# A change to a kernel

A Trainium2 kernel in raw Bass. Each change is traced through the code before it is run; then its result is given, and at the end why.

## The inputs

From the reference program:

~~~python
D_MODEL = 1024
BATCH = 1
SEQ = 512
DEPTH = 2
EPS = 1e-6
A_WIDTH = 256
A_GROUPS = 4
A_GROUP_DIM = A_WIDTH // A_GROUPS
A_CHUNK = 128
MLA_HEADS = 8
Q_LORA = 384
KV_LORA = 256
QK_NOPE = 64
QK_ROPE = 32
V_DIM = 64
QK_DIM = QK_NOPE + QK_ROPE
ROPE_THETA = 10000.0
Q_BLOCK = 128
POOL_WINDOWS = (2, 4, 8, 16)
C_WIDTH = 256
C_GROUP = C_WIDTH // len(POOL_WINDOWS)
N_BRANCH = 3
SPLITS = (A_WIDTH, 2 * A_WIDTH, 2 * A_WIDTH + Q_LORA, 2 * A_WIDTH + Q_LORA + KV_LORA,
          2 * A_WIDTH + Q_LORA + KV_LORA + QK_ROPE,
          2 * A_WIDTH + Q_LORA + KV_LORA + QK_ROPE + C_WIDTH)
IN_COLS = SPLITS[-1] + N_BRANCH * D_MODEL
PEER_HEADS = 8
N_KEYS = 128
N_EXPERTS = N_KEYS * N_KEYS
PEER_DKEY = 256
PEER_HALF = PEER_DKEY // 2
PEER_TOPK = 16
PEER_BLOCK = 128
kernel_name = "hybrid_gated_mixers_peer_trunk"
_drawn_inputs = setup_inputs
def setup_inputs(seed: int = 0) -> dict:
    key = jax.random.key(seed)
    ks = jax.random.split(key, 24)
    f32 = jnp.float32
    nrm = lambda k, shape, s: jax.random.normal(k, shape, f32) * s
    L, D = DEPTH, D_MODEL
    x = nrm(ks[0], (BATCH, SEQ, D), 1.0)
    c = nrm(ks[1], (BATCH, D), 1.0)
    offs = jax.random.randint(ks[2], (BATCH, 1), 0, 4096, dtype=jnp.int32)
    positions = (offs + jnp.arange(SEQ, dtype=jnp.int32)[None, :]).astype(jnp.int32)
    return {
        "x": x,
        "c": c,
        "positions": positions,
        "w_mod": nrm(ks[3], (L, D, 6 * D), 0.5 * D ** -0.5),
        "b_mod": nrm(ks[4], (L, 6 * D), 0.02),
        "w_in": nrm(ks[5], (L, D, IN_COLS), D ** -0.5),
        "w_s": nrm(ks[6], (L, A_GROUPS, A_CHUNK, A_CHUNK), A_CHUNK ** -0.5),
        "b_s": 1.0 + nrm(ks[7], (L, A_GROUPS, A_CHUNK), 0.02),
        "q_norm": 1.0 + nrm(ks[8], (L, Q_LORA), 0.02),
        "w_uq": nrm(ks[9], (L, Q_LORA, MLA_HEADS * QK_DIM), Q_LORA ** -0.5),
        "kv_norm": 1.0 + nrm(ks[10], (L, KV_LORA), 0.02),
        "w_ukv": nrm(ks[11], (L, KV_LORA, MLA_HEADS * (QK_NOPE + V_DIM)), KV_LORA ** -0.5),
        "w_pool": nrm(ks[12], (L, len(POOL_WINDOWS), C_GROUP, C_GROUP), C_GROUP ** -0.5),
        "pool_scale": 1.0 + nrm(ks[13], (L, C_WIDTH), 0.02),
        "w_a": nrm(ks[14], (L, A_WIDTH, D), A_WIDTH ** -0.5),
        "w_b": nrm(ks[15], (L, MLA_HEADS * V_DIM, D), (MLA_HEADS * V_DIM) ** -0.5),
        "w_c": nrm(ks[16], (L, C_WIDTH, D), C_WIDTH ** -0.5),
        "w_o": nrm(ks[17], (L, D, D), D ** -0.5),
        "w_pq": nrm(ks[18], (L, D, PEER_HEADS * PEER_DKEY), D ** -0.5),
        "sub_keys": nrm(ks[19], (L, PEER_HEADS, 2, N_KEYS, PEER_HALF), PEER_HALF ** -0.5),
        "u_tab": nrm(ks[20], (L, N_EXPERTS, D), D ** -0.5),
        "v_tab": nrm(ks[21], (L, N_EXPERTS, D), 0.5),
        "final_norm": 1.0 + nrm(ks[22], (D,), 0.02),
    }
def setup_inputs(seed=0):
    import zlib
    import numpy as np
    out = dict(_drawn_inputs(seed))
    spreads = {}
    factors = {'b_s': 7.287, 'q_norm': 8.0, 'kv_norm': 8.0, 'pool_scale': 6.129, 'final_norm': 2.831}
    for name, (base, spread) in spreads.items():
        noise = np.random.default_rng([zlib.crc32(name.encode()), seed]).standard_normal(out[name].shape)
        drawn = base * np.exp(spread * noise) if base else spread * noise
        out[name] = __import__('jax').numpy.asarray(drawn.astype(out[name].dtype))
    for name, factor in factors.items():
        out[name] = (out[name] * factor).astype(out[name].dtype)
    return out
~~~

## The kernel

This version passes the check below. Parts that the changes do not touch are left out, as marked.

~~~python
from concourse import bass, mybir
from concourse.alu_op_type import AluOpType as ALU
import numpy as np
ACT = mybir.ActivationFunctionType
AX = mybir.AxisListType.X
F32 = mybir.dt.float32
F32R = mybir.dt.float32r
I32 = mybir.dt.int32
U32 = mybir.dt.uint32
BF16 = mybir.dt.bfloat16
ds = bass.ds
P = 128
DEPTH = 2
D = 1024
KC = D // P
S = 512
TT = S // P
EPS = 1e-6
HEADS, NOPE, ROPE, VD = 8, 64, 32, 64
QK = NOPE + ROPE
HALF = ROPE // 2
Q_LORA, KV_LORA = 384, 256
# ... lines 23 to 28 stand in the diff
SD = DB * P
# ... lines 30 to 36 stand in the diff
QT = 4
QUADS = P // QT
N_MOD = 6 * KC
MOD_FIRST = 2 * KC
N_MODX = N_MOD - MOD_FIRST
N_IN = 36
# ... lines 43 to 63 stand in the diff
def order_of_panels():
    order = []
# ... lines 66 to 77 left out
def mixer_steps():
# ... lines 79 to 101 left out
    for two in ((("ya", 0), ("ya", 1)), (("ya", 2), ("ya", 3)), (("win", 0), ("win", 1)),
                (("pool", 0), ("pool", 1)), (("win", 2), ("win", 3)), (("pool", 2), ("pool", 3))):
# ... lines 104 to 121 left out
                steps.append(("y", rounded))
                rounded += 1
# ... lines 124 to 136 stand in the diff
assert QUADS_AT + PER_QUAD * QUADS == P
MADE_AT = {}
# ... lines 139 to 141 left out
MOD_AT = {30 + 6 * i: i for i in range(MOD_FIRST)}
Y_ORDER = (0, 1, 6, 7, 2, 3, 4, 5)
# ... lines 144 to 171 stand in the diff
    top_of = [nc.sbuf_base + -nc.sbuf_base % 32]
    def sb(name, shape, dt=F32, at=None):
        size = (2 if dt == BF16 else 4) * int(np.prod(shape[1:]))
        size += -size % 32
        off = top_of[0] if at is None else at
        if at is None:
            top_of[0] += size
        return nc.alloc_sbuf_tensor_at(name, shape, dt, offset=off)
    x_sb = sb("x_sb", [P, KC, S])
    mov_at = top_of[0]
    mov = sb("mov", [P, 2, KC, S], F32R)
# ... lines 183 to 188 left out
    fin = sb("fin", [P, KC])
    ident = sb("ident", [P, P])
# ... lines 191 to 201 stand in the diff
    pscale = sb("pscale", [P, 2])
    bn6 = sb("bn6", [P, TT, 6])
# ... lines 204 to 243 left out
    assert top_of[0] <= nc.sbuf_usable_end, top_of[0]
    top_of[0] = free
    hst = sb("hst", [P, 2, SD])
    topv = sb("topv", [P, TT, PH, TOPK])
    sel1 = sb("sel1", [P, TT, PH, TOPK])
# ... lines 249 to 257 stand in the diff
    htok_at = top_of[0]
    htok = sb("htok", [P, D])
    urow = sb("urow", [P, UR, D])
    act_in = sb("act_in", [P, SLOTS])
    aw = sb("aw", [P, SLOTS])
# ... lines 263 to 274 left out
    topc = sb("topc", [P, TT, TOPK])
# ... lines 276 to 280 left out
    top_of[0] = pick_at
# ... lines 282 to 287 left out
    top_of[0] = pick_at
# ... lines 289 to 303 left out
    ps = nc.alloc_psum_tensor("ps", [P, 8, S], F32)
    sem = nc.alloc_semaphore
# ... lines 306 to 312 left out
    c_ready, identr_made = sem("c_ready"), sem("identr_made")
# ... lines 314 to 317 left out
    t_ready, t_hi, mov_ready = sem("t_ready"), sem("t_hi"), sem("mov_ready")
# ... lines 319 to 329 left out
    gate_in = [sem(f"gate_in{i}") for i in range(6)]
    merged, merged_hi, merged_lo = sem("merged"), sem("merged_hi"), sem("merged_lo")
# ... lines 332 to 337 stand in the diff
        sem("htok_turned"), sem("htok_ready"), sem("idu_ready"), sem("idv_ready"))
    u_in = [sem(f"u_in{i}") for i in range(UR)]
    v_in = [sem(f"v_in{i}") for i in range(VR)]
    dot_done, aw_gelu, aw_ready, aw_turned = sem("dot_done"), sem("aw_gelu"), sem("aw_ready"), sem("aw_turned")
# ... lines 342 to 346 left out
    stage_out = [sem("stage_out0"), sem("stage_out1")]
# ... lines 348 to 352 left out
    dve_step, setup_step = sem("dve_step"), sem("setup_step")
    def raw_n(m):
        return RAW_OF[("m", m)] if m < M_T else N_HEAD + m - M_T
    def wait_raw(eng, l, m, more=0):
        n = raw_n(m)
        eng.wait_ge(raw_in[n % RAW], l * (16 * RAW_USES) + more * (16 // RAW) + 16 * (n // RAW + 1))
# ... lines 359 to 368 left out
    def gemm(pe, l, m, src=mov, more=0, more_half=0, rows=None, chunks=range(KC), cols=S):
# ... lines 370 to 372 left out
        for k in chunks:
# ... lines 374 to 378 left out
            mm = nc.tensor.matmul(o, w[:, 1, k], src[:, 0, k, :cols], start=False, stop=(k == KC - 1))
# ... lines 380 to 388 left out
    def sum_squares(pe, l, q, bank, first, last):
        pe.wait_ge(sq_ready, l * SQ_ALL + q + 1)
        mm = nc.tensor.matmul(ps[:, bank], ones[:], sq[:, q % 2], start=first, stop=last)
# ... lines 392 to 405 left out
    def settle(eng):
        eng.nop(nofuse=True)
# ... lines 408 to 473 left out
    def _(pool):
        pool.dma_start(c_act[:], c.to_broadcast([P, D])).then_inc(c_in, 16)
        pool.dma_start(pos_i[:], pos).then_inc(start_in, 16)
        pool.dma_start(frq[:], freq).then_inc(start_in, 16)
        pool.dma_start(fin[:], fin_gain).then_inc(start_in, 16)
        pool.dma_start(x_sb[:], xT).then_inc(x_in, 16)
# ... lines 480 to 485 stand in the diff
        nc.gpsimd.affine_select(out=ident[:], in_=ident[:], compare_op=ALU.not_equal, fill=1.0, base=0,
                                pattern=[[1, P]], channel_multiplier=-1)
        nc.gpsimd.affine_select(out=causal[:], in_=causal[:], compare_op=ALU.is_ge, fill=-1.0e30, base=0,
                                pattern=[[-1, P]], channel_multiplier=1)
        nc.gpsimd.iota(iota[:], [[1, P]], base=0, channel_multiplier=0,
                       allow_small_or_imprecise_dtypes=True).then_inc(consts_made, 1)
        pool.wait_ge(consts_made, 2)
        for half in range(2):
            pool.dma_start(g_d[half, 0:1, 0, :16], ones[0:1, :16]).then_inc(stage_out[half], 16)
        for l in range(DEPTH):
            pool.wait_ge(rope_made, 1)
# ... lines 497 to 499 left out
            pool.dma_start(pscale[:], one(pool_scale)).then_inc(params_in, 16)
            pool.dma_start(wpl[:].rearrange("p a b -> p (a b)"), one(w_pool)).then_inc(params_in, 16)
            pool.wait_ge(mov_ready, l * (3 * KC) + 2)
# ... lines 503 to 508 stand in the diff
                    settle(pool)
                    pool.dma_start(wsT[:].rearrange("p a b -> p (a b)"), one(w_sT)).then_inc(mid_in, 16)
                    pool.dma_start(bsb[:].rearrange("p a b -> p (a b)"),
                                   b_s[ds(l, 1)].to_broadcast([P, 4 * P])).then_inc(mid_in, 16)
# ... lines 513 to 532 left out
            def load_g(n):
                settle(pool)
                pool.dma_start(gt[:, n % 2].rearrange("p b a t -> p (b a t)"),
                               g_d[n].rearrange("p b x -> p (b x)")).then_inc(gt_in[n % 2], 16)
# ... lines 537 to 543 left out
            def gather_u(k):
                pool.wait_ge(dot_done, l * SLOTS + k + 1)
                settle(pool)
                pool.indirect_dma_start(urow[:, k % UR], None, u_rows,
                                        bass.IndirectOffsetOnAxis(idu[:, k:k + 1], 0)).then_inc(u_in[k % UR], 16)
            def gather_v(q):
                pool.wait_ge(quad_done, l * QUADS + q + 1)
                for j in range(QT):
                    slot = q % 2 * QT + j
# ... lines 553 to 589 stand in the diff
                pool.wait_ge(w_made, l * P + j + 1)
                if j + 4 < P:
                    load_h(j + 4)
                if j % AG == AG - 1 and j // AG + 2 < P // AG:
                    load_g(j // AG + 2)
# ... lines 595 to 598 left out
                if j == DOTS_V:
                    gather_v(0)
                    gather_v(1)
                    pool.wait_ge(dot_done, UR + l * SLOTS + SLOTS)
# ... lines 603 to 610 left out
    def _(pe):
        pe.wait_ge(consts_made, 2)
        pe.wait_ge(identr_made, 1)
        with pe.Fori(0, DEPTH) as l:
# ... lines 615 to 619 left out
            for kind, i in STEPS:
# ... lines 621 to 626 left out
                elif kind == "flip":
                    pe.wait_ge(*banked(FLIPPED[i], l))
                    pe.wait_ge(flip_used, 1 + l * N_FLIP + i)
                    for t in range(TT):
                        mm = nc.tensor.transpose(ps[:, 7, t * P:(t + 1) * P],
# ... lines 632 to 637 left out
                elif kind == "proj":
# ... lines 639 to 645 left out
                    w, ks, first, width = (uq, 3, 0, HEADS * QK) if i < TT else (ukv, 2, 3, HEADS * (NOPE + VD))
                    for c0 in range(0, width, S):
                        c1 = min(c0 + S, width)
                        for k in range(ks):
                            mm = nc.tensor.matmul(flat[:, c0:c1], lat[:, first + k, t * P:(t + 1) * P],
# ... lines 651 to 675 left out
                elif kind == "win":
# ... lines 677 to 681 left out
                    for n in range(TT):
                        o = ps[r0:r0 + 64, 4 + i % 2, n * P:(n + 1) * P]
                        mm = nc.tensor.matmul(o, zp[:, n, i * 64:(i + 1) * 64], band[:, i if n else 8 + i],
                                              start=True, stop=(n == 0))
                        if n:
                            mm = nc.tensor.matmul(o, zp[:, n - 1, i * 64:(i + 1) * 64], band[:, 4 + i],
                                                  start=False, stop=True)
                    mm.then_inc(side_ready, 1)
                elif kind == "pool":
# ... lines 691 to 694 left out
                    mm = nc.tensor.matmul(ps[r0:r0 + 64, 4 + i % 2], wpl[r0:r0 + 64, i // 2],
# ... lines 696 to 708 left out
                elif kind == "pt":
# ... lines 710 to 713 left out
                    for j in range(t + 1):
                        mm = nc.tensor.transpose(ps[:, 4 + i % 2, j * P:(j + 1) * P],
                                                 pr[:, i % 2, j * P:(j + 1) * P], ident[:])
                    mm.then_inc(pt_ready, 1)
                elif kind == "pv":
                    two, t = divmod(i, TT)
# ... lines 720 to 722 left out
                    for j in range(t + 1):
                        for b in range(2):
                            h = 2 * two + b
                            mm = nc.tensor.matmul(ps[64 * b:64 * b + 64, 6 + two % 2, t * P:(t + 1) * P],
# ... lines 727 to 733 left out
            for i in range(KC):
# ... lines 735 to 738 left out
                for n, k in enumerate(Y_ORDER):
                    if i == 0:
                        pe.wait_ge(mov_ready, l * 3 * KC + KC + n + 1)
                    b = (0, 0, 1, 1, 1, 1, 2, 2)[k]
                    first, last = k in (0, 2, 6), k in (1, 5, 7)
# ... lines 744 to 746 left out
                    mm = nc.tensor.matmul(o, w[:, 1, k], mov[:, 0, k], start=False, stop=last)
                mm.then_inc(gemm_done, 1)
            for i in range(KC):
                gemm(pe, l, M_WO + i, src=mrg, rows=(merged_lo, l * KC) if i == 0 else None)
                if i == 1:
                    pe.wait_ge(merged, l * KC + KC)
# ... lines 753 to 765 stand in the diff
                            pe.wait_ge(keys_in, l * 16 + 16)
                        pe.wait_ge(*banked(m - 2, l, two * (2 + T_U)))
                        pe.wait_ge(score_used, 1 + l * 2 * PH + two * 4 + (2 * h + side))
                        for t in range(TT):
                            mm = nc.tensor.matmul(ps[:, 2 + side, t * P:(t + 1) * P],
                                                  qh[:, side, t * P:(t + 1) * P],
# ... lines 772 to 801 stand in the diff
                        gemm(pe, l, M_G + jj, more=b * (2 * BLK_U), more_half=b * BLK_U, cols=SD)
                        pe.wait_ge(hot2_ready, l * N_G + b * (2 * BLK_U) + jj + 1)
                        pe.wait_ge(hot_ready, l * N_G + b * (2 * BLK_U) + jj + 1)
                        pe.wait_ge(stage_ready, 2 + l * N_G + b * (2 * BLK_U) + jj - 1)
                        for t in range(GT):
                            mm = nc.tensor.matmul(ps[:, 4 + 2 * (jj % 2) + t // 4, t % 4 * P:(t % 4 + 1) * P],
                                                  hot2[:, jj % 2, t], hotg[:, jj % 2, t], start=True, stop=True)
                        mm.then_inc(gmm_done, 1)
            experts(M_R2, REST // 4)
            pe.wait_ge(sel_act, l + 1)
            pe.wait_ge(stage_ready, 2 + l * N_G + N_G)
            def weigh(at, j, first=False, last=False):
                pe.wait_ge(lo_done, 1 + l * M_ALL + at + (M_V + j + 1))
                pe.wait_ge(w_ready, l * P + at + (j + 1))
                w = whl[:, (M_V + j) % RING]
                for half in range(2):
                    hi, lo = (w[:, b, 4 * half:4 * half + 4].rearrange("p k c -> p (k c)") for b in range(2))
                    for t in (1, 2, 0):
# ... lines 820 to 825 left out
                        mm = nc.tensor.matmul(o, glo, hi, start=False, stop=last)
# ... lines 827 to 829 left out
            def quad(it, s, first=False, last=False):
# ... lines 831 to 833 left out
                for half in range(2):
                    for j in range(QT):
                        mm = nc.tensor.matmul(ps[32 * j:32 * j + 32, 6 + half], wzs[:, s % 2, j],
# ... lines 837 to 861 left out
            for c in range(KC):
# ... lines 863 to 866 left out
                for t in range(TT):
                    mm = nc.tensor.transpose(ps[:, bank, t * P:(t + 1) * P], otok[:, t, c * P:(c + 1) * P], ident[:])
# ... lines 869 to 873 left out
    def _(act):
# ... lines 875 to 899 left out
        for l in range(DEPTH):
# ... lines 901 to 985 left out
            for i in range(KC):
# ... lines 987 to 990 left out
                nc.scalar.copy(mrg[:, 0, i], ytmp[:, i % 2]).then_inc(merged_hi, 1)
# ... lines 992 to 997 left out
            def post_u(a, m):
# ... lines 999 to 1003 left out
                settle(act)
                act.dma_start(h_d[a], hst[:, a % 2]).then_inc(h_out[a % 2], 16)
            for h in range(PH):
# ... lines 1007 to 1022 stand in the diff
                    one = hotg[:, e % 2, t]
                    ins = nc.scalar.activation(one, one, ACT.Copy, scale=gT[:, e * GT + t:e * GT + t + 1])
                ins.then_inc(hot_ready, 1)
            for n in range(REST):
                split_hi(act, l, M_R1 + n + LEAD)
                if n == REST - 1:
                    act.wait_ge(sel_dve, l + 1)
                    scale_hot(0)
# ... lines 1031 to 1038 stand in the diff
                    scale_hot(e + 1)
                post_u(A_G + e, M_G + e)
# ... lines 1041 to 1047 stand in the diff
                               ).then_inc(stage_ready, 1)
            def weight_hi(j):
# ... lines 1050 to 1052 left out
                nc.scalar.copy(wgthl[:, j % 2, 0], wgt[:, j % 2]).then_inc(w_hi, 1)
# ... lines 1054 to 1058 left out
            for j in range(P):
# ... lines 1060 to 1063 left out
                if j == AW_AT:
                    act.wait_ge(dot_done, UR + l * SLOTS + SLOTS)
                    nc.scalar.activation(aw[:], act_in[:], ACT.Gelu_apprx_tanh).then_inc(aw_gelu, 1)
            for half in range(2):
                for t in (2, 0):
                    if (half, t) == (1, 0):
                        act.wait_ge(gemm_done, 1 + l * M_ALL + M_ALL)
                    else:
                        act.wait_ge(v_done, l * (2 * DB - 1) + half * DB + (3, None, 2)[t])
                    nc.scalar.copy(otok[:, t, half * S:(half + 1) * S], ps[:, 2 * t + half]).then_inc(otok_act, 1)
        for q in range(KC):
            act.wait_ge(x_added, DEPTH * KC + q + 1)
            square(act, DEPTH, q, x_sb[:, q])
# ... lines 1077 to 1083 stand in the diff
        def first_columns(start, stop):
            for i in range(start, stop):
# ... lines 1086 to 1092 stand in the diff
        setup.link(last)
        magic, tau = 12582912.0, 2 * np.pi
        parts = [6.28125, 0.0019340515136718750]
        parts.append(tau - sum(parts))
        setup.link(nc.vector.tensor_scalar(turns[:], ang[:], 1.0 / tau, magic, ALU.mult, ALU.add))
# ... lines 1098 to 1108 left out
        def norm_h(l, which):
# ... lines 1110 to 1112 left out
            for c in range(KC + 1):
                if c < KC:
                    if c >= 2:
                        dve.wait_ge(mov_ready, l * 3 * KC + (0, 2 * KC)[which] + c - 1)
                    nc.vector.scalar_tensor_tensor(ht[:, c % 2], x_sb[:, c], mod[:, sc + c:sc + c + 1], root[:],
                                                   ALU.mult, ALU.mult).then_inc(t_ready, 1)
                if c:
                    n = which * KC + c - 1
                    dve.wait_ge(t_hi, l * 2 * KC + n + 1)
                    nc.vector.scalar_tensor_tensor(mov[:, 1, c - 1], ht[:, (c - 1) % 2],
                                                   mod[:, sh + c - 1:sh + c], mov[:, 0, c - 1].bitcast(F32),
                                                   ALU.add, ALU.subtract).then_inc(mov_ready, 1)
# ... lines 1125 to 1131 stand in the diff
            norm_h(l, 0)
            for kind, i in STEPS:
# ... lines 1134 to 1264 left out
            for i in range(KC):
# ... lines 1266 to 1274 left out
                for b in range(3):
                    last = nc.vector.scalar_tensor_tensor(
# ... lines 1277 to 1337 left out
            def pairs2():
                settle(dve)
                for t in range(TT):
                    last = nc.vector.max(topc[:, t, 8:], cand2[:, t])
                chain.link(last)
                settle(dve)
                for t in range(TT):
# ... lines 1345 to 1351 stand in the diff
            def key_of(h, side):
                e3 = eq[:].rearrange("p t k r -> p (t k) r")
                chain.link(nc.vector.tensor_tensor(
                    e3, abf[:, side].rearrange("p t k -> p (t k)").unsqueeze(2).to_broadcast([P, TT * TOPK, TOPK]),
                    iota[:, :TOPK].unsqueeze(1).to_broadcast([P, TT * TOPK, TOPK]), ALU.is_equal))
# ... lines 1357 to 1367 stand in the diff
                    if j == 3:
# ... lines 1369 to 1375 left out
                    if j == 7:
# ... lines 1377 to 1405 stand in the diff
                dve.wait_ge(gmm_done, 2 + l * N_G + e - 1)
                nc.vector.tensor_tensor(hotg[:, e % 2], eight(sel1T[:, e * GT:(e + 1) * GT]), io, ALU.is_equal
                                        ).then_inc(hot1_ready, 1)
                nc.vector.tensor_tensor(hot2[:, e % 2], eight(sel2T[:, e * GT:(e + 1) * GT]), io, ALU.is_equal
                                        ).then_inc(hot2_ready, 1)
            for n in range(REST):
                if n >= 2:
# ... lines 1413 to 1423 stand in the diff
                                            lbase[:], None, ALU.add).then_inc(idv_ready, 1)
                dots(n)
            for e in range(N_G):
                if e + 1 < N_G:
# ... lines 1428 to 1430 left out
            def weight(j):
# ... lines 1432 to 1436 left out
                nc.vector.tensor_tensor(wgt[:, j % 2].rearrange("p (b t) -> p b t", t=TB),
                                        hin[:, j % 4].rearrange("p (b t) -> p b t", t=TB),
                                        gt[:, j // 4 % 2, :, j % 4], ALU.mult).then_inc(w_made, 1)
# ... lines 1440 to 1477 left out
            for half in range(2):
                dve.wait_ge(v_done, l * (2 * DB - 1) + half * DB + 1)
                nc.vector.tensor_copy(otok[:, 1, half * S:(half + 1) * S], ps[:, 2 + half]).then_inc(otok_dve, 1)
                dve.wait_ge(quad_done, 2 + l * QUADS + QUADS)
                nc.vector.tensor_copy(otok[:, DB, half * S:(half + 1) * S], ps[:, 6 + half]).then_inc(otok_dve, 1)
            chain.link(nc.vector.tensor_scalar(lbase[:], lbase[:], float(N_EXP), None, ALU.add))
            for c in range(KC):
                dve.wait_ge(otok_turned, l * KC + c + 1)
# ... lines 1486 to 1495 stand in the diff
            nc.vector.scalar_tensor_tensor(x_sb[:, c], x_sb[:, c], fin[:, c:c + 1], root[:], ALU.mult, ALU.mult
# ... lines 1497 to 1516 left out
def kernel(**inputs):
# ... lines 1518 to 1523 left out
    at = np.cumsum([0, 256, 256, Q_LORA, KV_LORA, ROPE, 256, 3 * D])
# ... lines 1525 to 1527 left out
    host = {
# ... lines 1529 to 1550 left out
        "v_tab": a["v_tab"].reshape(L * P, P, D),
        "fin_gain": _columns(a["final_norm"]),
    }
    nc = bacc.Bacc("TRN2", target_bir_lowering=False, num_devices=1)
# ... lines 1555 to 1561 stand in the diff
~~~

## The check

Each version is built for the chip and then run in the instruction-level simulator with its race detector on. The run must end, and the outputs must be finite and agree with the reference within bounds. A version can fail by a data race, a semaphore race, a deadlock, NaN or inf, wrong values, a read of memory that it has not written, or a refusal by the build. The simulator fills memory that was never written with NaN and refuses most reads of bytes that still belong to an earlier tile.

## Change 1, to the kernel above

~~~diff
--- before.py
+++ after.py
@@ -23,6 +23,7 @@
 WINDOWS = (2, 4, 8, 16)
 SCALE = 1.0 / float(np.sqrt(QK))
 NEG = -3.0e38
+MAGIC = 12582912.0
 PH, TOPK, NKEYS = 8, 16, 128
 TB = 32
 DB = 3
@@ -30,7 +31,7 @@
 NTB = SD // TB
 AG = 4
 GT = 8
-N_G = SD // GT
+N_G = (DB - 1) * P // GT
 SLOTS = PH * TOPK
 N_EXP = NKEYS * NKEYS
 UR, VR = 6, 8
@@ -43,21 +44,24 @@
 P_KR, P_ZV, P_ZU, P_ZP, P_GATE = 5, 6, 8, 10, 12
 FLIPPED = (P_KR, P_ZV, P_ZV + 1, P_ZP, P_ZP + 1)
 N_FLIP = len(FLIPPED)
-T_U = 8
+T_U = 10
 N_T = PH * (2 + T_U)
 REST = 8
 BLK_U = 4
+OH = SD - P
+TS = DB - 1
+N_OH = OH // TB
 M_ABC = N_IN
 M_WO = M_ABC + KC
 M_T = M_WO + KC
 M_R1 = M_T + N_T
 M_G = M_R1 + REST
-M_R2 = M_G + NTB * BLK_U
+M_R2 = M_G + N_G
 M_V = M_R2 + REST
 M_ALL = M_V + P
 A_R1 = PH * T_U
 A_G = A_R1 + REST
-A_R2 = A_G + NTB * BLK_U
+A_R2 = A_G + N_G
 N_BANKED = M_V // 2
 RAW, RING = 4, 4
 LEAD = 2
@@ -124,13 +128,16 @@
     steps.append(("y", rounded))
     assert p == N_IN and rounded == KC - 1
     return steps
-LATE_U = 2 * REST + NTB * BLK_U
-DOTS_V = 24
+LATE_U = 2 * REST + N_G
+DOTS_H = (0, 0, 0, 0, 0, 0, 0, 0, 0, 1, 1, 2)
+DOTS_A = sum(DOTS_H) * (PH - 1)
+DOTS_V = 21
 DOTS = [0, 0] + [2] * (REST - 2) + [1, 2] * (N_G // 2) + [2] * (REST - 2) + [0, 0] + [1, 1, 2] * (DOTS_V // 3)
+assert len(DOTS_H) == 2 + T_U
 def unit(u):
     return u // 8 * 2 + u % 2, u // 2 % TT
 def dots_by(p):
-    return sum(DOTS[:p + 1])
+    return DOTS_A + sum(DOTS[:p + 1])
 assert dots_by(LATE_U + DOTS_V - 1) == SLOTS
 SEL_AT = 5
 AW_AT, QUADS_AT, PER_QUAD = 25, 32, 3
@@ -144,28 +151,14 @@
 STEPS = mixer_steps()
 HALVED = {i for kind, i in STEPS if kind == "half"}
 class Chain:
-    def __init__(self, eng, sem, per_layer):
-        self.eng, self.sem, self.per_layer = eng, sem, per_layer
-        self.layer, self.base, self.n = 0, 0, 0
-    def start(self, layer):
-        self.layer, self.base, self.n = layer * self.per_layer, 0, 0
-    def mark(self, ins):
+    def __init__(self, eng, sem):
+        self.eng, self.sem, self.n = eng, sem, 0
+    def link(self, ins):
         ins.then_inc(self.sem, 1)
         self.n += 1
-    def wait(self):
-        self.eng.wait_ge(self.sem, self.layer + self.base + self.n)
-    def link(self, ins):
-        self.mark(ins)
-        self.wait()
-    def enter(self, i, count):
-        self.outer, self.inner, self.count = self.base, self.n, count
-        self.base, self.n = i * count + (self.base + self.n), 0
-    def leave(self, times):
-        assert self.n == self.count, (self.n, self.count)
-        self.base, self.n = self.outer, self.inner + times * self.count
-DVE_CHAIN = 266
+        self.eng.wait_ge(self.sem, self.n)
 def build_trunk(nc, xT, c, pos, freq, bands, w_mod, b_mod, w_in, w_sT, b_s, qkv_gain, w_uq, w_ukv,
-                w_pool, pool_scale, w_abc, w_o, w_pq, keysT, uT_tab, u_rows, v_tab, fin_gain, out, dve_chain):
+                w_pool, pool_scale, w_abc, w_o, w_pq, keysT, uT_tab, u_rows, v_tab, fin_gain, out):
     gate_d = nc.dram_tensor("gate_spill", [3 * KC, P, S], F32, kind="Internal").ap()
     h_d = nc.dram_tensor("expert_spill", [P, P, SD], F32, kind="Internal").ap()
     g_d = nc.dram_tensor("weight_spill", [P // AG, P, NTB, AG * TB], F32, kind="Internal").ap()
@@ -191,11 +184,14 @@
     identr = sb("identr", [P, P], F32R)
     lbase = sb("lbase", [P, 1])
     ones = sb("ones", [P, P])
+    causal_at = top_of[0]
     causal = sb("causal", [P, P])
+    zero = sb("zero", [P, P], at=causal_at)
     ident16 = sb("ident16", [P, P], BF16)
     causal16 = sb("causal16", [P, P], BF16)
     iota = sb("iota", [P, P])
     eps = sb("eps", [P, 1])
+    tokat = sb("tokat", [P, 1])
     cos = sb("cos", [P, TT, HALF])
     sin = sb("sin", [P, TT, HALF])
     gain = sb("gain", [P, 5])
@@ -249,9 +245,11 @@
     sel2 = sb("sel2", [P, TT, PH, TOPK])
     den = sb("den", [P, TT * PH])
     dinv = sb("dinv", [P, TT * PH])
-    sel1T = sb("sel1T", [P, S])
-    sel2T = sb("sel2T", [P, S])
-    gT = sb("gT", [P, SD])
+    sel1T = sb("sel1T", [P, SD])
+    sel2T = sb("sel2T", [P, SD])
+    gT = sb("gT", [P, OH])
+    place = sb("place", [P, 3, TOPK])
+    idg = sb("idg", [P, SLOTS], U32)
     idf = sb("idf", [P, 2, P])
     idu = sb("idu", [P, SLOTS], U32)
     idv = sb("idv", [P, QUADS, QT], U32)
@@ -332,6 +330,7 @@
     score_ready, score_used = sem("score_ready"), sem("score_used")
     h_out = [sem("h_out0"), sem("h_out1")]
     g_sub, g_exp, g_norm = sem("g_sub"), sem("g_exp"), sem("g_norm")
+    idg_ready, sc_out, zero_out, zero_made = sem("idg_ready"), sem("sc_out"), sem("zero_out"), sem("zero_made")
     sel_turned, sel_act, sel_dve = sem("sel_turned"), sem("sel_act"), sem("sel_dve")
     hot1_ready, hot2_ready = sem("hot1_ready"), sem("hot2_ready")
     htok_turned, htok_ready, idu_ready, idv_ready = (
@@ -480,6 +479,9 @@
         nc.gpsimd.memset(ones[:], 1.0)
         nc.gpsimd.memset(eps[:], EPS)
         nc.gpsimd.memset(lbase[:], 0.0)
+        for q in range(P // TB):
+            nc.gpsimd.iota(tokat[q * TB:(q + 1) * TB], [[1, 1]], base=(N_OH + q) * AG * TB, channel_multiplier=1,
+                           allow_small_or_imprecise_dtypes=True)
         nc.gpsimd.memset(causal[:], 0.0)
         nc.gpsimd.memset(ident[:], 0.0).then_inc(consts_made, 1)
         pool.wait_ge(consts_made, 1)
@@ -503,6 +505,13 @@
             settle(pool)
             pool.dma_start(uq[:].rearrange("p a b -> p (a b)"), one(w_uq)).then_inc(params_in, 16)
             pool.dma_start(ukv[:].rearrange("p a b -> p (a b)"), one(w_ukv)).then_inc(params_in, 16)
+            if l == 0:
+                pool.wait_ge(identr_made, 1)
+                nc.gpsimd.memset(zero[:], 0.0).then_inc(zero_made, 1)
+                pool.wait_ge(zero_made, 1)
+            for b in range(N_OH, NTB):
+                pool.dma_start(g_d[:, :, b].rearrange("a p x -> p a x"),
+                               zero[:].unsqueeze(1).to_broadcast([P, P // AG, P])).then_inc(zero_out, 16)
             for j in range(3 * KC):
                 if j == 0:
                     pool.wait_ge(proj_ready, l * 2 * TT + 2 * TT)
@@ -553,37 +562,56 @@
                     settle(pool)
                     pool.indirect_dma_start(vrow[:, slot], None, v_tab.rearrange("a p d -> (a p) d"),
                                             bass.IndirectOffsetOnAxis(idv[:, q, j:j + 1], 0)).then_inc(v_in[slot], 16)
-            pool.wait_ge(idu_ready, l + 1)
-            for k in range(UR):
-                gather_u(k)
+            def scatter(h):
+                pool.wait_ge(idg_ready, l * PH + h + 1)
+                pool.wait_ge(g_norm, l * PH + h + 1)
+                pool.wait_ge(sc_out, l * (16 * SLOTS) + 16 * TOPK * h)
+                for k in range(h * TOPK, (h + 1) * TOPK):
+                    settle(pool)
+                    pool.indirect_dma_start(g_d.rearrange("a p b (x o) -> (a p b x) o", o=1),
+                                            bass.IndirectOffsetOnAxis(idg[:, k:k + 1], 0),
+                                            topv[:, TS].rearrange("p h k -> p (h k)")[:, k:k + 1], None,
+                                            compute_op=ALU.add).then_inc(sc_out, 16)
+            pool.wait_ge(zero_out, (l + 1) * (16 * (NTB - N_OH)))
+            for h in range(PH):
+                pool.wait_ge(idu_ready, l * PH + h + 1)
+                if h == 0:
+                    for k in range(UR):
+                        gather_u(k)
+                scatter(h)
+                if h + 1 < PH:
+                    for k in range(h * sum(DOTS_H), (h + 1) * sum(DOTS_H)):
+                        gather_u(k + UR)
             for n in range(LATE_U):
-                for k in range(dots_by(n - 1) if n else 0, dots_by(n)):
+                for k in range(dots_by(n - 1) if n else DOTS_A, dots_by(n)):
                     if k + UR < SLOTS:
                         gather_u(k + UR)
                 b = n - REST
-                if 0 <= b < NTB * BLK_U and b % BLK_U == BLK_U - 1:
+                if b == 0:
+                    pool.wait_ge(sc_out, (l + 1) * (16 * SLOTS))
+                if 0 <= b < N_G and b % BLK_U == BLK_U - 1:
                     b //= BLK_U
                     pool.wait_ge(stage_ready, 2 + l * N_G + b * BLK_U + BLK_U)
                     settle(pool)
                     to, tile = g_d[:, :, b].rearrange("a p x -> p a x"), stage[:, b % 2].rearrange("p (g a) t -> p g (a t)", a=AG)
-                    if b == NTB - 1:
+                    if b == N_OH - 1:
                         pool.dma_start(to[:, :2], tile[:, :2]).then_inc(head_out, 16)
                         to, tile = to[:, 2:], tile[:, 2:]
                     pool.dma_start(to, tile).then_inc(stage_out[b % 2], 16)
-                r = n - REST - NTB * BLK_U
+                r = n - REST - N_G
                 if r == 0:
                     for a in range(4):
                         pool.wait_ge(h_out[a % 2], 16 + l * (8 * P) + 16 * (a // 2 + 1))
                         load_h(a)
                 if r == 1:
-                    pool.wait_ge(stage_out[0], 16 + l * (8 * NTB) + 8 * NTB)
-                    pool.wait_ge(stage_out[1], 16 + l * (8 * NTB) + 8 * NTB - 16)
+                    pool.wait_ge(stage_out[0], 16 + l * (8 * N_OH) + 8 * N_OH)
+                    pool.wait_ge(stage_out[1], 16 + l * (8 * N_OH) + 8 * N_OH - 16)
                     pool.wait_ge(head_out, l * 16 + 16)
                     load_g(0)
                     load_g(1)
             for half in range(2):
                 pool.wait_ge(h_out[half], 16 + l * (8 * P) + 8 * P)
-            pool.wait_ge(stage_out[1], 16 + l * (8 * NTB) + 8 * NTB)
+            pool.wait_ge(stage_out[1], 16 + l * (8 * N_OH) + 8 * N_OH)
             pool.wait_ge(gemm_done, 1 + l * M_ALL + M_V)
             pool.wait_ge(idv_ready, l + 1)
             for j in range(P):
@@ -753,13 +781,20 @@
             pe.wait_ge(sq_used, 1 + l * SQ_ALL + SQ_H2 + KC - 1)
             nc.tensor.matmul(ps[:, 2], ones[:], root[:], start=True, stop=False)
             sum_squares(pe, l, SQ_H2 + KC - 1, 2, False, True)
-            settle(pe)
-            with pe.Fori(0, PH // 2) as two:
+            def turn_rows():
+                for c in range(KC):
+                    o = ps[:, 4 + c // 4, c % 4 * P:(c % 4 + 1) * P]
+                    nc.tensor.matmul(o, mov[:, 0, c, SD:], identr[:], start=True, stop=False)
+                    mm = nc.tensor.matmul(o, mov[:, 1, c, SD:], identr[:], start=False, stop=True)
+                mm.then_inc(htok_turned, 1)
+            def two_heads(two, first=False):
                 for n in range(2 * (2 + T_U)):
                     h, j = divmod(n, 2 + T_U)
                     m = M_T + n
                     gemm(pe, l, m, more=two * (2 * (2 + T_U)), more_half=two * (2 + T_U),
-                         rows=None if n else (mov_ready, l * 3 * KC + 2 * KC), cols=S if j < 2 else SD)
+                         rows=(mov_ready, l * 3 * KC + 2 * KC) if first and n == 0 else None, cols=S if j < 2 else SD)
+                    if first and n == 1:
+                        turn_rows()
                     if j in (2, 3):
                         side = j - 2
                         if n == 2:
@@ -772,30 +807,30 @@
                                                   keys[:, ds(two * 4 + (2 * h + side), 1)].rearrange("p o k -> p (o k)"),
                                                   start=True, stop=True)
                         mm.then_inc(score_ready, 1)
+            two_heads(0, first=True)
+            settle(pe)
+            with pe.Fori(1, PH // 2) as two:
+                two_heads(two)
             def experts(first_m, times):
                 settle(pe)
                 with pe.Fori(0, times) as i:
                     for j in range(4):
                         gemm(pe, l, first_m + j, more=i * 4, more_half=i * 2, cols=SD)
-            for c in range(KC):
-                o = ps[:, 4 + c // 4, c % 4 * P:(c % 4 + 1) * P]
-                nc.tensor.matmul(o, mov[:, 0, c, SD:], identr[:], start=True, stop=False)
-                mm = nc.tensor.matmul(o, mov[:, 1, c, SD:], identr[:], start=False, stop=True)
-            mm.then_inc(htok_turned, 1)
             for n in range(REST):
                 gemm(pe, l, M_R1 + n, cols=SD)
                 if n == SEL_AT:
                     pe.wait_ge(htok_ready, l + 1)
                     pe.wait_ge(score_used, 1 + l * 2 * PH + 2 * PH)
-                    pe.wait_ge(g_norm, l + 1)
+                    pe.wait_ge(g_norm, l * PH + PH)
+                    pe.wait_ge(idg_ready, l * PH + PH)
                     for b, src in ((2, sel1), (3, sel2), (4, topv)):
-                        for t in range(TT if b < 4 else DB):
-                            mm = nc.tensor.transpose(ps[:, b, t * P:(t + 1) * P],
+                        for at, t in enumerate((0, 1, DB) if b < 4 else (0, 1)):
+                            mm = nc.tensor.transpose(ps[:, b, at * P:(at + 1) * P],
                                                      src[:, t].rearrange("p h k -> p (h k)"), ident[:])
                     mm.then_inc(sel_turned, 1)
             pe.wait_ge(sel_dve, l + 1)
             settle(pe)
-            with pe.Fori(0, NTB // 2) as b:
+            with pe.Fori(0, N_OH // 2) as b:
                 for half in range(2):
                     for j in range(BLK_U):
                         jj = half * BLK_U + j
@@ -1007,16 +1042,18 @@
                 for j in range(2 + T_U):
                     m = M_T + h * (2 + T_U) + j
                     split_hi(act, l, m + LEAD)
+                    if j == 9:
+                        act.wait_ge(g_sub, l * PH + h + 1)
+                        nc.scalar.activation(topv[:, :, h], topv[:, :, h], ACT.Exp).then_inc(g_exp, 1)
+                    if h == 0 and j == 4:
+                        act.wait_ge(htok_turned, l + 1)
+                        nc.scalar.copy(htok[:], ps[:, 4:6].rearrange("p b c -> p (b c)")).then_inc(htok_ready, 1)
                     if j < 2:
                         act.wait_ge(gemm_done, 1 + l * M_ALL + m + 1)
                         act.wait_ge(score_ready, 1 + l * 2 * PH + h * 2)
                         nc.scalar.copy(qh[:, j], ps[:, m % 2]).then_inc(bank_free[m % 2], 1)
                     else:
                         post_u(h * T_U + j - 2, m)
-            act.wait_ge(g_sub, l + 1)
-            nc.scalar.activation(topv[:], topv[:], ACT.Exp).then_inc(g_exp, 1)
-            act.wait_ge(htok_turned, l + 1)
-            nc.scalar.copy(htok[:], ps[:, 4:6].rearrange("p b c -> p (b c)")).then_inc(htok_ready, 1)
             def scale_hot(e):
                 act.wait_ge(hot1_ready, l * N_G + e + 1)
                 for t in range(GT):
@@ -1031,8 +1068,8 @@
                 post_u(A_R1 + n, M_R1 + n)
                 if n == SEL_AT:
                     act.wait_ge(sel_turned, l + 1)
-                    nc.scalar.copy(sel1T[:], ps[:, 2])
-                    nc.scalar.copy(sel2T[:], ps[:, 3]).then_inc(sel_act, 1)
+                    nc.scalar.copy(sel1T[:], ps[:, 2, :SD])
+                    nc.scalar.copy(sel2T[:], ps[:, 3, :SD]).then_inc(sel_act, 1)
             for e in range(N_G):
                 split_hi(act, l, M_G + e + LEAD)
                 if e + 1 < N_G:
@@ -1041,7 +1078,7 @@
                 act.wait_ge(gmm_done, 2 + l * N_G + e + 1)
                 if e % BLK_U == 0:
                     b = e // BLK_U
-                    act.wait_ge(stage_out[b % 2], 16 + l * (8 * NTB) + 16 * (b // 2))
+                    act.wait_ge(stage_out[b % 2], 16 + l * (8 * N_OH) + 16 * (b // 2))
                 bank, at = 4 + 2 * (e % 2), e % BLK_U * GT
                 nc.scalar.copy(stage[:, e // BLK_U % 2, :, at:at + GT],
                                ps[:, bank:bank + 2].rearrange("p b (t a) -> p a (b t)", a=P)
@@ -1077,7 +1114,7 @@
         take_root(act, DEPTH, 0, D)
     @block.vector
     def _(dve):
-        chain = Chain(dve, dve_step, dve_chain)
+        chain = Chain(dve, dve_step)
         dve.wait_ge(c_ready, 1)
         nc.vector.tensor_tensor(c_act[:], c_act[:], c_sig[:], ALU.mult).then_inc(c_ready, 1)
         dve.wait_ge(c_ready, 2)
@@ -1086,7 +1123,7 @@
                 dve.wait_ge(mod0_in[i % 4], 16 * (i // 4 + 1))
                 mod_column(mod[:, i:i + 1], mod0[:, i % 4], mod0_done)
         dve.wait_ge(start_in, 16 * N_START)
-        setup = Chain(dve, setup_step, 0)
+        setup = Chain(dve, setup_step)
         setup.link(nc.vector.tensor_copy(pos_f[:], pos_i[:]))
         for t in range(TT):
             last = nc.vector.tensor_scalar(ang[:, t], frq[:], pos_f[:, t:t + 1], None, ALU.mult)
@@ -1125,7 +1162,6 @@
                 if not which and c in (1, KC):
                     split_lo(dve, l, c // KC)
         for l in range(DEPTH):
-            chain.start(l)
             dve.wait_ge(bias_in, l * 16 + 16)
             chain.link(nc.vector.tensor_tensor(mod[:, :MOD_FIRST], mod[:, :MOD_FIRST], bmod[:, :MOD_FIRST], ALU.add))
             chain.link(nc.vector.tensor_scalar(mod[:, KC:2 * KC], mod[:, KC:2 * KC], 1.0, None, ALU.add))
@@ -1345,7 +1381,8 @@
                     last = nc.vector.max_index(posu[:, t, 8:], topc[:, t, 8:], cand2[:, t])
                 chain.link(last)
             def places(h):
-                nc.vector.tensor_copy(topv[:, :, h], topc[:])
+                nc.vector.tensor_tensor(topv[:, :, h], topc[:], topc[:, :, 0:1].to_broadcast([P, TT, TOPK]), ALU.subtract
+                                        ).then_inc(g_sub, 1)
                 nc.vector.tensor_single_scalar(abu[:, 0], posu[:], 4, ALU.logical_shift_right)
                 chain.link(nc.vector.tensor_single_scalar(abu[:, 1], posu[:], 15, ALU.bitwise_and))
                 chain.link(nc.vector.tensor_copy(abf[:], abu[:]))
@@ -1357,11 +1394,44 @@
                 chain.link(nc.vector.tensor_tensor(
                     eq[:], eq[:], i12[:, :, side].unsqueeze(2).to_broadcast([P, TT, TOPK, TOPK]), ALU.mult))
                 chain.link(nc.vector.tensor_reduce((sel1, sel2)[side][:, :, h], eq[:], AX, ALU.add))
+            def shares(h):
+                dve.wait_ge(g_exp, l * PH + h + 1)
+                sums, share = den[:, h * TT:(h + 1) * TT], topv[:, :, h]
+                chain.link(nc.vector.tensor_reduce(sums, share, AX, ALU.add))
+                chain.link(nc.vector.reciprocal(dinv[:, h * TT:(h + 1) * TT], sums))
+                nc.vector.tensor_tensor(share, share, dinv[:, h * TT:(h + 1) * TT].unsqueeze(2).to_broadcast([P, TT, TOPK]),
+                                        ALU.mult).then_inc(g_norm, 1)
+            def chosen(h):
+                hs = slice(h * TOPK, (h + 1) * TOPK)
+                first, second = sel1[:, TS, h], sel2[:, TS, h]
+                nc.vector.scalar_tensor_tensor(idf[:, 0, hs], sel1[:, DB, h], float(NKEYS), sel2[:, DB, h], ALU.mult, ALU.add)
+                nc.vector.scalar_tensor_tensor(place[:, 1], second, float(NTB * AG), first, ALU.mult, ALU.add)
+                chain.link(nc.vector.tensor_scalar(place[:, 0], first, -1.5, 0.25, ALU.add, ALU.mult))
+                nc.vector.tensor_scalar(idu[:, hs], idf[:, 0, hs], lbase[:], None, ALU.add).then_inc(idu_ready, 1)
+                chain.link(nc.vector.tensor_scalar(place[:, 0], place[:, 0], MAGIC, MAGIC, ALU.add, ALU.subtract))
+                chain.link(nc.vector.scalar_tensor_tensor(place[:, 2], place[:, 0], float(P * NTB * AG - AG), place[:, 1],
+                                                          ALU.mult, ALU.add))
+                nc.vector.tensor_scalar(idg[:, hs], place[:, 2], float(TB), tokat[:], ALU.mult, ALU.add
+                                        ).then_inc(idg_ready, 1)
+            def dots_between(k0, k1):
+                for k in range(k0, k1):
+                    if k == 0:
+                        dve.wait_ge(htok_ready, l + 1)
+                    dve.wait_ge(u_in[k % UR], l * 16 * len(range(k % UR, SLOTS, UR)) + 16 * (k // UR + 1))
+                    nc.vector.tensor_tensor_reduce(urow[:, k % UR], urow[:, k % UR], htok[:], 1.0, 0.0, ALU.mult, ALU.add,
+                                                   act_in[:, k:k + 1]).then_inc(dot_done, 1)
             for h in range(PH):
                 for j in range(2 + T_U):
                     split_lo(dve, l, M_T + h * (2 + T_U) + j + LEAD)
                     if j < 2 and h:
                         key_of(h - 1, j)
+                    if j == 1 and h:
+                        chosen(h - 1)
+                    if j == 10:
+                        shares(h)
+                    if h:
+                        at = (h - 1) * sum(DOTS_H)
+                        dots_between(at + sum(DOTS_H[:j]), at + sum(DOTS_H[:j + 1]))
                     if j == 2:
                         best(h, 0)
                         rest(0)
@@ -1377,29 +1447,13 @@
                         pairs2()
                     if j == 8:
                         places(h)
-            t3 = topv[:].rearrange("p t h k -> p (t h) k")
-            chain.link(nc.vector.tensor_copy(den[:], t3[:, :, 0]))
-            nc.vector.tensor_tensor(t3, t3, den[:].unsqueeze(2).to_broadcast([P, TT * PH, TOPK]), ALU.subtract
-                                    ).then_inc(g_sub, 1)
             key_of(PH - 1, 0)
             split_lo(dve, l, M_R1 + LEAD)
             key_of(PH - 1, 1)
-            chain.link(nc.vector.scalar_tensor_tensor(idf[:, 0], sel1[:, DB].rearrange("p h k -> p (h k)"), float(NKEYS),
-                                                      sel2[:, DB].rearrange("p h k -> p (h k)"), ALU.mult, ALU.add))
-            nc.vector.tensor_scalar(idu[:], idf[:, 0], lbase[:], None, ALU.add).then_inc(idu_ready, 1)
+            chosen(PH - 1)
             split_lo(dve, l, M_R1 + 1 + LEAD)
-            dve.wait_ge(g_exp, l + 1)
-            chain.link(nc.vector.tensor_reduce(den[:], t3, AX, ALU.add))
-            chain.link(nc.vector.reciprocal(dinv[:], den[:]))
-            nc.vector.tensor_tensor(t3, t3, dinv[:].unsqueeze(2).to_broadcast([P, TT * PH, TOPK]), ALU.mult
-                                    ).then_inc(g_norm, 1)
             def dots(n):
-                for k in range(dots_by(n - 1) if n else 0, dots_by(n)):
-                    if k == 0:
-                        dve.wait_ge(htok_ready, l + 1)
-                    dve.wait_ge(u_in[k % UR], l * 16 * len(range(k % UR, SLOTS, UR)) + 16 * (k // UR + 1))
-                    nc.vector.tensor_tensor_reduce(urow[:, k % UR], urow[:, k % UR], htok[:], 1.0, 0.0, ALU.mult, ALU.add,
-                                                   act_in[:, k:k + 1]).then_inc(dot_done, 1)
+                dots_between(dots_by(n - 1) if n else DOTS_A, dots_by(n))
             eight = lambda x: x.unsqueeze(2).to_broadcast([P, GT, P])
             io = iota[:].unsqueeze(1).to_broadcast([P, GT, P])
             def hot(e):
@@ -1413,11 +1467,11 @@
                     split_lo(dve, l, M_R1 + n + LEAD)
                 if n == SEL_AT + 1:
                     dve.wait_ge(sel_turned, l + 1)
-                    nc.vector.tensor_copy(gT[:], ps[:, 4, :SD]).then_inc(sel_dve, 1)
+                    nc.vector.tensor_copy(gT[:], ps[:, 4, :OH]).then_inc(sel_dve, 1)
                     dve.wait_ge(sel_dve, l + 1)
                     dve.wait_ge(sel_act, l + 1)
                     hot(0)
-                    chain.link(nc.vector.scalar_tensor_tensor(idf[:, 1], sel1T[:, SD:], float(NKEYS), sel2T[:, SD:],
+                    chain.link(nc.vector.scalar_tensor_tensor(idf[:, 1], sel1T[:, OH:], float(NKEYS), sel2T[:, OH:],
                                                               ALU.mult, ALU.add))
                     nc.vector.tensor_scalar(idv[:].rearrange("p i j -> p j i"),
                                             idf[:, 1].rearrange("p (j i) -> p j i", j=QT),
@@ -1486,10 +1540,6 @@
                 bank = c % 4 * 2 + c // 4
                 nc.vector.scalar_tensor_tensor(x_sb[:, c], ps[:, bank], mod[:, 5 * KC + c:5 * KC + c + 1], x_sb[:, c],
                                                ALU.mult, ALU.add).then_inc(x_added, 1)
-            if dve_chain:
-                assert chain.n == dve_chain, chain.n
-            else:
-                print("dve chain", chain.n)
         rstd(dve, DEPTH, 0)
         dve.wait_ge(rstd_ready, DEPTH * 4 + 1)
         for c in range(KC):
@@ -1555,7 +1605,7 @@
     args = {k: nc.dram_tensor(f"in_{k}", v.shape, mybir.dt.from_np(v.dtype), kind="ExternalInput").ap()
             for k, v in host.items()}
     args["out"] = nc.dram_tensor("out_x", (P, KC, S), F32, kind="ExternalOutput").ap()
-    build_trunk(nc, dve_chain=DVE_CHAIN, **args)
+    build_trunk(nc, **args)
     r = run_bass_kernel_spmd(nc, [{f"in_{k}": v for k, v in host.items()}], core_ids=[0])
     got = r.results[0]["out_x"]
     return np.ascontiguousarray(got.transpose(1, 0, 2).reshape(D, S).T)[None]
~~~

### Trace

1. Hunks in order.
- Constants: `MAGIC`; `N_G` = 32 (was 48); `T_U` = 10; `OH` = 256, `TS` = 2, `N_OH` = 8; `DOTS_H`, `DOTS_A`, `DOTS_V` = 21.
- `Chain` keeps one running count.
- SBUF: `zero` at `causal_at`, `tokat`, `place`, `idg`; `sel1T`, `sel2T` and `gT` are narrower.
- Semaphores: `idg_ready`, `sc_out`, `zero_out`, `zero_made`.
- Pool: iota into `tokat`; zero fill of `g_d[:, :, 8:12]`; `scatter(h)`; the stage waits use `N_OH`.
- PE: `turn_rows` (banks 4, 5) moves into the peeled `two_heads(0)`; fewer transposes; `Fori(0, N_OH // 2)`.
- ACT: Exp per head at j = 9; `htok` copy at h = 0, j = 4.
- DVE: `places` subtracts; new `shares`, `chosen`, `dots_between`.

2. Counts. `sum(DOTS_H)` = 4, so `DOTS_A` = 28. `sum(DOTS)` = 12 + 48 + 12 + 28 = 100, and the total 128 equals `SLOTS`. `LATE_U + DOTS_V` = 69 equals the length 8 + 32 + 8 + 21. Expert panels: 80 + 8 + 32 + 8 = 128, unchanged. `N_T` = 96, and `M_T` = 52, so the parity of `m` holds. The PE stride of 24 keeps ring slots modulo 4. The DVE layer loop is a Python `range`, so the running `Chain.n` equals the true semaphore count.

3. `zero` over `causal`. Does the memset overtake a reader of `causal`? It follows `pool.wait_ge(identr_made, 1)` and `mov_ready >= 2`, a DVE increment made after the DVE setup. The line that derives `causal16` is left out, as are the attention lines, so the readers of `causal` cannot be named. The fill DMAs are issued after `pool.wait_ge(zero_made, 1)`, which orders their read.

4. `tokat`. Four iotas cover partitions 0, 32, 64, 96 with bases 8·128 up to 11·128, exact in fp32. The later `consts_made` increment is a Pool completion behind them. The first read, in `chosen(0)`, lies behind PE work that began with `pe.wait_ge(consts_made, 2)`.

5. Scatter address. `g_d` is [32, 128, 12, 128]. The flat index is a·196608 + p·1536 + b·128 + (first%4)·32 + token%32. The code gives `place[:,2]` = (first//4)·6140 + 48·second + first. Times 32 this is (first//4)·196608 + 1536·second + (first%4)·32, and `tokat` adds b·128 + token%32. These match. Rounding: (first − 1.5)/4 is −0.375, −0.125, 0.125, 0.375 for first = 0..3, all rounding to 0; first = 127 gives 31.375, rounding to 31. The maximum is below 6,291,456 < 2^24. Each partition has its own token offset, so the indices within one DMA are unique.

6. Concurrent accumulates. The Trainium skill, DMA: Bandwidth & Descriptors, states that an accumulating DMA loses a write landing beside it on the same bytes. Across heads, `pool.wait_ge(sc_out, l*2048 + 256*h)` waits for every earlier scatter; only 16h DMAs have been issued at that point, so the value is reached only with all complete. Within a head the 16 DMAs, k = 16h..16h+15, have only `settle(pool)` between them, a nop that waits for nothing. They hit distinct elements, because one token's top 16 are distinct (first, second) pairs. The declared destination of each is the whole of `g_d`. The Trainium skill does not say whether the detector goes by that pattern or by resolved addresses, so this stays open as a possible race.

7. Zero fill against its neighbours. The first scatter follows `pool.wait_ge(zero_out, (l+1)*64)`, the full count of four DMAs. In layer 1 the fill overwrites what `load_g` read in layer 0. The fill follows `mov_ready >= 26`, which DVE raises after `weight(127)`; the `gt_in` waits inside `weight` are left out. The initial write to `g_d[half, 0:1, 0, :16]` increments `stage_out`, which ACT waits for only at `e = 0`, after the scatters. Its bytes are in b = 0 and the scatters land in b = 8..11, so they are disjoint by address, though under the same open question as step 6. Stage stores come after `sc_out >= (l+1)*2048` at `b == 0`, and so does `load_g(0)`.

8. Softmax per head. `places(h)` at j = 8 increments `g_sub`, ACT at j = 9 waits l·8+h+1, and `shares(h)` at j = 10 waits `g_exp`. A cycle through the ring? DVE reaches `places` after `split_lo(m8+2)`, which needs ACT's `split_hi` of step j = 8, already issued before the j = 9 wait. No cycle forms. `topc` is next written in head h+1, behind several chain links. Scatter reads `topv[:, TS]` after `g_norm >= l*8+h+1`.

9. `chosen(h)`. Inputs `sel1`, `sel2` end in `chain.link`. `idf` and `place[:,1]` are issued before the linked `place[:,0]` instruction, on a strict FIFO queue, and read after its wait. The in-place MAGIC step and `place[:,2]` are linked. The write to `idg` reads `place[:,2]`, whose next write is a head later.

10. Gathers and dots. Pool: `idu_ready` 1, gathers 0..5, `scatter(0)`, then `gather_u(k + UR)` with k = 0..3, that is `gather_u(6..9)`. As printed, `gather_u(k)` opens with `dot_done >= l*128 + k + 1`. For `gather_u(0)` this needs a preset; the passing wait `dot_done >= UR + l*SLOTS + SLOTS` shows an offset of 6. So `gather_u(6)` waits 7, which is dot 0 and frees slot 0. Dots 0..3 run in head 1 at j = 9, 10, 11, using slots 0..3.

11. Are the indices ready? In trip h the gathers reach column 4h+9, and `idu` is written up to 16h+15. For h = 6 that is 33 against 111. Dots of head h+1 are 4h..4h+3, gathered in trip h−1 or earlier. Pool trip h needs `chosen(h)` at head h+1, j = 1, ahead of those dots. The late loop resumes at k = 28, gathering 34 onward, with no gap and no cycle.

12. `turn_rows`. It now follows gemm n = 1. Gemm n = 0 waits `mov_ready` row by row, so all of `mov` is ready; the row waits are in left-out lines. Each `start=True` group closes before the next opens in the bank. Are banks 4, 5 free? Their last mixer users are left out. DVE's `norm_h(l, 1)` follows the merge, so the `mov_ready` wait covers them. The next PE write to bank 4 waits `htok_ready`. `htok` and `urow` go live during the head loop: `topc` is declared after them and `pick_at` is left out, so an overlap with the selection scratch cannot be tested.

13. Transposes. Banks 2, 3 hold tiles 0, 1, 3; `sel1T[:, OH:]` is tile 3, as `idv` needs. `hot(31)` reads columns 248..255, inside `gT`. The stage counts are four stores per half, 64 = 8·`N_OH`, and the last even-odd wait 16 + 64 − 16 fits the split store at b = 7. In layer 1, rewrites of `idg` and `topv` follow the `sc_out` wait through `load_g` and `weight`.

14. Weighing. Counts, addresses and waits agree in every printed place, and no fault is certain. The riskiest new access is the scatter-add into `g_d`. It is closed against the fill by the `zero_out` wait, across heads by the `sc_out` wait, and within a head only by distinct indices. A data race report there, or on the left-out aliasing of steps 3 and 12, is the main alternative. The forecast is a pass.

Verdict before the run: it passes the check (chance of passing: 60 in 100).

### Result

The version failed with a data race.

~~~text
RaceCondition: Serialization hazard (Pool instruction with Q7 core 2 writing SBUF partitions 32-47 then Pool instruction with Q7 core 0 writing SBUF partitions 32-47): the earlier instruction is Pool instruction #12 and engine Pool is only synchronized with Pool instructions through #4 when the current instruction issues; two Q7 cores both reading, or both writing, the same 16 SBUF partitions at the same time can corrupt data and hang the Pool engine (seen on trn2 hardware). Make the Pool engine wait for the earlier instruction's completion before it issues the current one.
Earlier instruction:
I-1410 :  PL Memset out=[dt.float32@lbase_60_set:[[1, 128], [1, 1]]] mode=Const constant=0 
Current instruction:
I-1412 :  PL Iota out=[dt.float32@tokat_68_set+32:[[1, 32], [1, 1]]] pattern=[[1, 1]] base=1152 channel_multiplier=1 
~~~

## Trying a fix

The message pairs I-1410, the memset of `lbase` (Pool instruction #12), with I-1412, the iota into `tokat` at partition 32 with base 1152 = (8 + 1)·128. Cores are counted from the operand's start, so core 2 writes partitions 32-47 for the memset and core 0 writes them for the iota. Pool is synchronized only through #4: the change put its four iotas before any wait on a compute increment. The slices at 64 and 96 meet the same memsets, and the full memsets of `causal` and `ident` behind the iotas meet them in reverse. A repair that keeps the slices between full-height Pool writes needs a completion wait or an explicit drain on both sides. After `pool.wait_ge(consts_made, 1)` the first exists already; `zero_made` can supply the second without shifting `consts_made`, on which PE waits for 2.

~~~diff
--- before.py
+++ after.py
@@ -480,10 +480,12 @@
         nc.gpsimd.memset(eps[:], EPS)
         nc.gpsimd.memset(lbase[:], 0.0)
-        for q in range(P // TB):
-            nc.gpsimd.iota(tokat[q * TB:(q + 1) * TB], [[1, 1]], base=(N_OH + q) * AG * TB, channel_multiplier=1,
-                           allow_small_or_imprecise_dtypes=True)
         nc.gpsimd.memset(causal[:], 0.0)
         nc.gpsimd.memset(ident[:], 0.0).then_inc(consts_made, 1)
         pool.wait_ge(consts_made, 1)
+        for q in range(P // TB):
+            last = nc.gpsimd.iota(tokat[q * TB:(q + 1) * TB], [[1, 1]], base=(N_OH + q) * AG * TB, channel_multiplier=1,
+                                  allow_small_or_imprecise_dtypes=True)
+        last.then_inc(zero_made, 1)
+        pool.wait_ge(zero_made, 1)
         nc.gpsimd.affine_select(out=ident[:], in_=ident[:], compare_op=ALU.not_equal, fill=1.0, base=0,
                                 pattern=[[1, P]], channel_multiplier=-1)
@@ -509,5 +511,5 @@
                 pool.wait_ge(identr_made, 1)
                 nc.gpsimd.memset(zero[:], 0.0).then_inc(zero_made, 1)
-                pool.wait_ge(zero_made, 1)
+                pool.wait_ge(zero_made, 2)
             for b in range(N_OH, NTB):
                 pool.dma_start(g_d[:, :, b].rearrange("a p x -> p a x"),
~~~

The wait for `consts_made` 1 completes the full-width memsets before the slices, and the wait for `zero_made` 1 completes the slices before the first `affine_select`. The four slices use disjoint partitions on cores 0 and 1. The memset of `zero` brings `zero_made` to 2, as its new wait asks, and `consts_made` still ends at 2 behind `tokat`. The main risk is a hidden fault in the scatters into `g_d` or in left-out aliasing. Chance of passing: 62 in 100.

The patched version passed the check.

The pass confirms the cause and the cure. The wait for `consts_made` stands ahead of the slices and a `zero_made` wait behind them, both on completions of compute instructions. This gives up the overlap of the iotas with their Pool neighbours and keeps the whole change. Neither wait was tested alone, the left-out aliasing stays unread, and the patched version was not run on a chip.

## Why change 1 failed

The message supplies the rule: two Q7 cores must not both read, or both write, the same 16 partitions at once. Here the two writes go to different tensors. Before the change, the neighbouring memsets all started at partition 0, so each core kept its own partitions. The Trainium skill, GPSIMD Engine Reference, warns that consecutive Pool instructions are no barrier between cores. Whether the two cores meet on a chip depends on timing, and this version was not run on one.

The trace in hindsight. Step 4 visited the faulty lines: "Four iotas cover partitions 0, 32, 64, 96 ... The later `consts_made` increment is a Pool completion behind them." It checked the values and the first reader of `tokat`, but not the neighbours on the Pool queue. That silence amounts to assuming that Pool writes to different tensors need no order. The slices stood between full-height memsets of `lbase` and `causal` with no `pool.wait_ge` on either side, which was reason to open the question.

Step 14, "waits agree in every printed place, and no fault is certain", is therefore false. The counts and addresses of steps 2, 5 and 10 recount correctly.

Three slips had no part in the failure. In step 7, ACT waits for the initial write of half 1 at `e = 4`, not at `e = 0`. In step 11, the columns for the dots of head 1 are gathered in trip 0 itself, ahead of `scatter(0)`. In step 13, `gT` is read by ACT's `scale_hot(31)`, while `hot(31)` reads `sel1T` and `sel2T`.

The scatter-add suspicion of steps 6 and 14 was not the fault: the patched version keeps those lines and passes, which settles nothing about the chip.

To carry over. When a change adds a Pool compute instruction whose operand starts at another partition than its Pool neighbours' operands, as these `iota` calls do, check for a completion wait between it and each Pool instruction before or after it in which a different Q7 core also reads, or also writes, the same 16 partitions, even in other tensors.
